# A change to a kernel

A Trainium2 kernel in raw Bass for eight cores. Each change is traced through the code before it is run; then its result is given, and at the end why.

## The inputs

From the reference program:

~~~python
D_MODEL = 2048
BATCH = 4
SEQ = 4096
DEPTH = 1
HEAD_DIM = 128
D_ATTN = D_MODEL // 2
N_ATTN_HEADS = D_ATTN // HEAD_DIM
D_GMLP = D_MODEL - D_ATTN
N_GMLP_HEADS = D_GMLP // HEAD_DIM
D_MIX = D_ATTN + D_GMLP
CHUNK = 128
Q_BLOCK = 128
D_FF = 4 * D_MODEL
EPS = 1e-6
def setup_inputs(seed: int = 0) -> dict:
    key = jax.random.key(seed)
    ks = jax.random.split(key, 20)
    L = DEPTH
    nrm = jax.random.normal
    x = nrm(ks[0], (BATCH, SEQ, D_MODEL), jnp.float32)
    norm_mix_g = 1.0 + 0.02 * nrm(ks[1], (L, D_MODEL), jnp.float32)
    w_qkv = nrm(ks[2], (L, D_MODEL, 3 * D_ATTN), jnp.float32) * D_MODEL ** -0.5
    w_f = nrm(ks[3], (L, D_MODEL, N_ATTN_HEADS), jnp.float32) * 0.1 * D_MODEL ** -0.5
    w_g = nrm(ks[4], (L, D_MODEL, 2 * D_GMLP), jnp.float32) * D_MODEL ** -0.5
    w_in = jnp.concatenate([w_qkv, w_f, w_g], axis=-1)
    b_f = jax.random.uniform(ks[5], (L, N_ATTN_HEADS), jnp.float32, 1.0, 5.0)
    gmlp_ln_g = 1.0 + 0.02 * nrm(ks[6], (L, D_GMLP), jnp.float32)
    gmlp_ln_b = 0.02 * nrm(ks[7], (L, D_GMLP), jnp.float32)
    w_s = nrm(ks[8], (L, N_GMLP_HEADS, CHUNK, CHUNK), jnp.float32) * CHUNK ** -0.5
    b_s = 1.0 + 0.1 * nrm(ks[9], (L, N_GMLP_HEADS, CHUNK), jnp.float32)
    attn_out_g = 1.0 + 0.02 * nrm(ks[10], (L, D_ATTN), jnp.float32)
    gmlp_out_g = 1.0 + 0.02 * nrm(ks[11], (L, D_GMLP), jnp.float32)
    w_out = nrm(ks[12], (L, D_MIX, D_MODEL), jnp.float32) * D_MIX ** -0.5
    norm_ffn_g = 1.0 + 0.02 * nrm(ks[13], (L, D_MODEL), jnp.float32)
    w_ff1 = nrm(ks[14], (L, D_MODEL, D_FF), jnp.float32) * D_MODEL ** -0.5
    w_ff2 = nrm(ks[15], (L, D_FF, D_MODEL), jnp.float32) * D_FF ** -0.5
    norm_final_g = 1.0 + 0.02 * nrm(ks[16], (D_MODEL,), jnp.float32)
    return {"x": x, "norm_mix_g": norm_mix_g, "w_in": w_in, "b_f": b_f,
            "gmlp_ln_g": gmlp_ln_g, "gmlp_ln_b": gmlp_ln_b, "w_s": w_s, "b_s": b_s,
            "attn_out_g": attn_out_g, "gmlp_out_g": gmlp_out_g, "w_out": w_out,
            "norm_ffn_g": norm_ffn_g, "w_ff1": w_ff1, "w_ff2": w_ff2,
            "norm_final_g": norm_final_g}
~~~

## The kernel

This version passes the check below. Parts that the changes do not touch are left out, as marked.

~~~python
import contextlib
import itertools
import numpy as np
import concourse.bass as bass
import concourse.mybir as mybir
from concourse.bass_utils import run_bass_kernel_spmd
F32 = mybir.dt.float32
BF16 = mybir.dt.bfloat16
U8 = mybir.dt.uint8
I32 = mybir.dt.int32
AF = mybir.ActivationFunctionType
ALU = mybir.AluOpType
# ... lines 13 to 15 left out
DM = 2048
NH = 8
DFF = 8192
NCH = 4
KC = DM // 128
DA = NH * 128
EC = 2 * NH
NOWN = NCH * 512
NTOT = 2 * NOWN
DIN = 5 * DA + NH
NT = 2 * NCH
NBLK = NTOT // 128
NDG = DM // 512
NFG = DFF // 2048
# ... lines 30 to 39 left out
        self.off = 0
        self.n = 0
    def alloc(self, name, shape, dtype):
        nb = (4 if dtype == F32 else 2) * int(np.prod(shape[1:]))
        off = (self.off + 31) // 32 * 32
        assert off + nb <= self.size, "SBUF arena overflow at %s: %d + %d > %d" % (name, off, nb, self.size)
        self.n += 1
        t = self.nc.alloc_sbuf_tensor_at("%s_%d" % (name, self.n), list(shape), dtype, offset=self.base + off)
        self.off = off + nb
        return t
class Chain:
    def __init__(self, e, sem):
        self.e, self.sem, self.n = e, sem, 0
    def did(self, ins):
        ins.then_inc(self.sem, 1)
        self.n += 1
    def settle(self):
        self.e.wait_ge(self.sem, self.n)
def build():
# ... lines 59 to 85 left out
    MTs = dscr("MTs", [EC, 128, NOWN])
# ... lines 87 to 98 left out
    for fg in range(NFG):
# ... lines 100 to 105 left out
    for fg in range(NFG):
# ... lines 107 to 113 left out
    def then_piece(name, by, upto, slot=None):
# ... lines 115 to 118 left out
        ring_order.append((name, slot, n_slot[slot], by, upto))
# ... lines 120 to 128 left out
    for tt in range(NCH):
        pieces_in_turn(["ff1_0_%d" % fq for fq in range(4)], "f1")
        for fg in range(NFG):
            if fg + 1 < NFG:
                pieces_in_turn(["ff1_%d_%d" % (fg + 1, fq) for fq in range(4)], "f1")
            if fg == NFG - 1 and tt + 1 < NCH:
                pieces_in_turn(out_names, "op")
            if fg == NFG - 1 and tt == NCH - 1:
# ... lines 137 to 145 left out
    def h2_banks(tt):
        return (0, 1) if tt == 0 else (4, 5)
    op_order = [by_block(tt == 0) for tt in range(NCH)]
    f2_order = [[by_block(tt == NCH - 1 and fg == NFG - 1) for fg in range(NFG)] for tt in range(NCH)]
    A = Arena(nc, 207 * 1024)
    ident_f = A.alloc("ident_f", [128, 128], F32)
    ident_b = A.alloc("ident_b", [128, 128], BF16)
# ... lines 153 to 157 left out
    g1col = A.alloc("g1col", [128, KC], F32)
    g2col = A.alloc("g2col", [128, KC], F32)
# ... lines 160 to 166 left out
    RR = A.alloc("RR", [128, 2, NOWN // 128], F32)
    RR0 = A.alloc("RR0", [128, 2, NOWN // 128], F32)
    rsA = A.alloc("rsA", [128, 32], F32)
# ... lines 170 to 175 stand in the diff
    hT = [A.alloc("hT%d" % i, [128, KC, 512], BF16) for i in range(4)]
    vst_off = A.off
    vst = A.alloc("vst", [128, NH, 4, 128], BF16)
# ... lines 179 to 186 stand in the diff
    xin_first = [A.alloc("xin_first%d" % i, [128, DM], F32) for i in range(2)]
    A.off = ut_end
    wsT = A.alloc("wsT", [128, NH, 128], BF16)
# ... lines 190 to 197 left out
    A.off = x_off
# ... lines 199 to 205 left out
    t1 = [A.alloc("t1_%d" % i, [128, 4, 128], F32) for i in range(2)]
    sqb = A.alloc("sqb", [128, 2, NH, 128], BF16)
    sq_end = A.off
    A.off = g_off
# ... lines 210 to 219 left out
    FH = A.alloc("FH", [128, 3, NH, NBLK // 2], BF16)
    NTB, NP = 3, 6
    g_end = A.off
    A.off = g_end
# ... lines 224 to 226 left out
    A.off = vst_off
    KT0 = [A.alloc("KT0_%d" % i, [128, 2, 512], BF16) for i in range(2)]
    V0 = [A.alloc("V0_%d" % i, [128, 2, 4, 128], BF16) for i in range(2)]
    A.off = ut_off + NH * 512 * 2
    Tb0 = [A.alloc("Tb0_%d" % i, [128, 512], F32) for i in range(NTB)]
    Lc0 = A.alloc("Lc0", [128, 512], F32)
    A.off = gv_off
    acc0 = [A.alloc("acc0_%d" % i, [128, 512], F32) for i in range(2)]
    an0 = [A.alloc("an0_%d" % i, [128, 512], F32) for i in range(2)]
    A.off = x_off
# ... lines 237 to 240 left out
    A.off = mark
# ... lines 242 to 249 left out
    A.off = hT_off
# ... lines 251 to 253 left out
    h2T = A.alloc("h2T", [128, KC, 512], BF16)
    A.off = h_off
# ... lines 256 to 264 left out
    A.off = gf_off
# ... lines 266 to 272 left out
    A.off = max(A.off, sq_end)
    rj_off = A.off
    junk2 = A.alloc("junk2", [128, DM], BF16)
    A.off = rj_off
    rtmp = [A.alloc("rtmp%d" % i, [128, 512], F32) for i in range(2)]
    st8 = A.alloc("st8", [128, 16], F32)
    A.off = at0_off
    xnb2 = [A.alloc("xnb2_%d" % i, [128, DM], BF16) for i in range(4)]
    A.off = at0_off
    ost_last = [A.alloc("ost_last%d" % i, [128, DM], F32) for i in range(2)]
    A.off = at1_off
    ost = [A.alloc("ost%d" % i, [128, DM], F32) for i in range(2)]
    A.off = at1_off
    wring.append(A.alloc("wring3", [128, 16, 512], BF16))
    A.off = x1_0_off
    wring.append(A.alloc("wring4", [128, 16, 512], BF16))
    KTu, Vu = [], []
    for i, off in enumerate((x1_0_off, x1_1_off)):
        A.off = off
# ... lines 292 to 303 left out
    ps = [nc.alloc_psum_tensor("ps%d" % i, [128, 512], F32) for i in range(8)]
    def psb(i):
        return ps[i][:].bitcast(BF16)
    PS_T, PS_R, PS_F = (0, 1), (2, 3, 4, 5), 6
# ... lines 308 to 317 left out
    for oi in range(NT):
# ... lines 319 to 323 left out
    for pi, t in q_order:
# ... lines 325 to 330 left out
        for pi in range(NPG):
# ... lines 332 to 343 left out
    PS_S, PS_O = ((0, 1), (2, 3)), ((6, 7), (4, 5))
# ... lines 345 to 381 left out
    for qi in range(NCH):
        banks = PS_S[min(qi, 1)]
        for k in range(n_steps(qi)):
            g = item_at(qi, k)
            if g is not None:
                s_no["S", g] = len(s_by)
                s_bank.append(banks[len(s_by) % len(banks)])
                s_by.append(("S", g + 1))
            u = unit_ending(qi, k - LAG)
            if u is not None:
                s_no["L", u] = len(s_by)
                s_bank.append(banks[len(s_by) % len(banks)])
                s_by.append(("L", u + 1))
    M_ALL = 2 * (NFG - 1) * 16 + 16
# ... lines 396 to 411 left out
    for tt in range(NCH - 1):
# ... lines 413 to 415 left out
    with contextlib.ExitStack() as es:
        def sem(name):
            return es.enter_context(nc.semaphore(name))
        s_cast = {name: sem("cast_" + name) for name in cast_order}
        s_const, s_gconst = sem("consts"), sem("gmlp_consts")
        s_w = {name: sem("w_" + name) for name in list(w_slot) + ["f"]}
        s_ring = [sem("ring%d" % i) for i in range(5)]
        s_x = [sem("xin%d" % i) for i in range(4)]
# ... lines 424 to 430 stand in the diff
        s_x1 = [sem("x1_%d" % i) for i in range(2)]
        s_out = [sem("out%d" % i) for i in range(2)]
        s_pool0, s_cst = sem("pool_consts"), sem("dve_consts")
        s_mm, s_f, s_tr = sem("group_done"), sem("f_done"), sem("transposed")
        s_mix, s_ssq = sem("mixed"), sem("ssq_done")
        s_evD, s_evA, s_fe, s_hT = sem("emptied_dve"), sem("emptied_act"), sem("f_emptied"), sem("hT_ready")
        s_sq, s_xn, s_dv = sem("x_squared"), sem("x_normed"), sem("dve_chain")
        s_vln, s_t1, s_gm, s_sqb, s_mw, s_ssqe = sem("vln"), sem("t1"), sem("gm"), sem("gm_squared"), sem("mst_written"), sem("ssq_emptied")
        s_lfe, s_lfl, s_cum, s_FH = sem("gate_exp"), sem("gate_log"), sem("gate_cum"), sem("FH_ready")
        s_ft, s_fsb = sem("F_transposed"), sem("F_copied")
        s_S, s_T, s_P, s_M, s_PV = sem("S"), sem("T"), sem("P"), sem("P_masked"), sem("PV")
        s_acc, s_sums, s_lnl = sem("P_added"), sem("sums"), sem("ln_sums")
        s_lc, s_an, s_pl, s_SQ, s_astw, s_ssqa = sem("Lc"), sem("an"), sem("pool_chain"), sem("SQ"), sem("ast"), sem("ssqa")
        s_RR = sem("RR")
        s_op, s_ope = sem("outproj"), sem("outproj_added")
# ... lines 446 to 451 stand in the diff
        N_SSQ = NCH * 4
        def projections_over(e):
# ... lines 454 to 458 left out
            e.wait_ge(s_mw, 2 * N_SSQ)
            e.wait_ge(s_ssqe, 2)
# ... lines 461 to 467 stand in the diff
                tt, b = ORDER[n // 4], n % 4
                src, r0 = (x_own, tt * 512) if tt < NCH else (x_ext, (tt - NCH) * 512)
                if n >= 6:
                    e.wait_ge(s_xn, n - 1)
                elif n >= 4:
# ... lines 473 to 476 left out
            for dst, src in ((par[:, 0:1], par_d[:]), (g1col[:], g1col_d[:]), (g2col[:], g2col_d[:]), (gacol[:], gacol_d[:]),
                             (ggcol[:], ggcol_d[:]), (bfb[:], bf_d[0:1, :].partition_broadcast(128)), (wsTf[:], wsT_d[:])):
                e.dma_start(out=dst, in_=src).then_inc(s_const, 16)
            for n in range(4, 4 * NT):
# ... lines 481 to 483 left out
            def fill_ring(upto):
                while ring[0] < min(upto, len(ring_order)):
                    name, slot, n, by, until = ring_order[ring[0]]
                    e.wait_ge(s_cast[name], 16)
                    if slot in last:
                        e.wait_ge(s_done[last[slot][0]], last[slot][1])
                    elif slot == 4:
                        e.wait_ge(s_fo, 4 * (NCH - 1))
                    else:
                        e.wait_ge(s_mm, use_done(*under[slot]))
                    e.dma_start(out=wring[slot][:], in_=pieces[name][0][:]).then_inc(s_ring[slot], 16)
                    last[slot] = (by, until)
                    ring[0] += 1
# ... lines 497 to 506 left out
                e.dma_start(out=values(u)[:, :, 0:4 * (qi + 1), :], in_=Vs[h].rearrange("p (x s) d -> p x s d", x=2)[:, :, 0:4 * (qi + 1), :]).then_inc(s_uv[i], 16)
            def load_merged(tt):
# ... lines 509 to 518 stand in the diff
                e.dma_start(out=x1b[tt % 2][:], in_=x_own[tt * 512:(tt + 1) * 512, :].rearrange("(b p) d -> p b d", p=128)).then_inc(s_x1[tt % 2], 16)
            def load_gfin(tt):
                n = tile_items[tt + 1][0] + tile_items[tt + 1][1]
# ... lines 522 to 527 left out
            e.wait_ge(s_xn, 4 * NT)
            e.wait_ge(s_tr, 8 * NT)
            e.wait_ge(s_vst, 16 * NT)
            for i in range(NPG):
                e.wait_ge(s_kst[i], 16 * (NT + 1))
# ... lines 533 to 544 left out
            fill_ring(2)
            load_merged(0)
            fill_ring(4)
# ... lines 548 to 550 left out
            pos = 4
            for tt in range(NCH):
                nxt = tt + 1 < NCH
                m0, m1 = m_range(tt)
                fill_ring(pos + 2)
                for m in range(M_ALL):
                    if nxt and tt >= 1 and m == m0 - 4:
                        load_unit(NH * (tt + 1))
                        load_unit(NH * (tt + 1) + 1)
                    if m % 4 == 3:
                        fill_ring(pos + m // 4 + 3)
                    for u in units_through[tt, m] if nxt else ():
                        if (u + 2) // NH == tt + 1:
                            load_unit(u + 2)
                    if nxt and m == m1 + 1:
                        load_x1(tt + 1)
                        load_gfin(tt)
                    if nxt and m == m1 + 4:
# ... lines 569 to 575 stand in the diff
            for i in range(2):
                e.wait_ge(s_out[i], 16 * (2 * NCH))
        @block.tensor
        def _(e):
# ... lines 580 to 588 left out
            def x_transpose(oi, b, half):
                n = 8 * oi + 2 * b + half
                e.wait_ge(s_xn, 4 * oi + b + 1)
                if n >= 2:
                    e.wait_ge(s_hT, n - 1)
                for c in range(8):
                    k = half * 8 + c
                    ins = e.transpose(out=psb(PS_T[half])[:, c * 128:(c + 1) * 128], in_=xnb[b][:, k * 128:(k + 1) * 128], identity=ident_b[:])
                ins.then_inc(s_tr, 1)
            def by_feature(kind, t, pi, j, hTt, i=None):
                n = use_no[kind, t, pi, j]
                name = "%s%d" % (kind, pi)
                e.wait_ge(s_w[name], 16)
                bank_free(n)
                for c in range(KC):
                    ins = e.matmul(ps[PS_R[n % 4]][:], lhsT=W[w_slot[name]][:, c, j * 128:(j + 1) * 128], rhs=hTt[:, c, :], start=(c == 0), stop=(c == KC - 1))
                    if c == KC - 1:
                        ins.then_inc(s_mm, 1)
# ... lines 607 to 609 left out
            def by_token(kind, t, pi, b, hTt):
                n = use_no[kind, t, pi, b]
                name = "%s%d" % (kind, pi)
                e.wait_ge(s_w[name], 16)
                bank_free(n)
                for c in range(KC):
                    ins = e.matmul(ps[PS_R[n % 4]][:], lhsT=hTt[:, c, b * 128:(b + 1) * 128], rhs=W[w_slot[name]][:, c, :], start=(c == 0), stop=(c == KC - 1))
                ins.then_inc(s_mm, 1)
            def mix(g):
                e.wait_ge(s_vln, g + 1)
                for hh in range(2):
                    bank = 7 if hh == 0 else PS_F
                    if g >= 1:
                        e.wait_ge(s_t1, 2 * (g - 1) + hh + 1)
                    else:
                        e.wait_ge(s_an, NH)
                    for j in range(4):
                        h = hh * 4 + j
                        ins = e.matmul(ps[bank][:, j * 128:(j + 1) * 128], lhsT=vln[g % 2][:, h * 128:(h + 1) * 128], rhs=wsT[:, h, :], start=True, stop=True)
                    ins.then_inc(s_mix, 1)
            def gm_squares(g):
# ... lines 631 to 633 left out
                for h in range(NH):
                    ins = e.matmul(ps[sq_bank(g)][:, g:g + 1], lhsT=sqb[:, g % 2, h, :], rhs=ones_b[:, 0:1], start=(h == 0), stop=(h == NH - 1))
                ins.then_inc(s_ssq, 1)
# ... lines 637 to 679 left out
            def attn_squares(qi):
                e.wait_ge(s_SQ, qi + 1)
                for b in range(4):
                    ins = e.matmul(ps[PS_S[min(qi, 1)][0]][:, b:b + 1], lhsT=SQ[min(qi, 1)][:, b * 128:(b + 1) * 128], rhs=ones_f[:, 0:1], start=True, stop=True)
                ins.then_inc(s_ssqa, 1)
# ... lines 685 to 687 left out
            for oi in range(NT):
                hTt = hT[oi % 4]
                e.wait_ge(s_hT, 8 * (oi + 1))
# ... lines 691 to 698 left out
                else:
                    e.wait_ge(s_fe, oi)
                for b in range(4):
                    for c in range(KC):
                        ins = e.matmul(ps[PS_F][:, b * NH:(b + 1) * NH], lhsT=hTt[:, c, b * 128:(b + 1) * 128], rhs=Wf[:, c, :],
                                       start=(c == 0), stop=(c == KC - 1))
                ins.then_inc(s_f, 1)
            for i, ((pi, t), j) in enumerate(itertools.product(q_order, range(4))):
                if i == 8:
                    e.wait_ge(s_fsb, 1)
                by_feature("q", t, pi, j, hT[t], i)
                if i == 3:
                    e.wait_ge(s_lfl, 1)
                    e.wait_ge(s_hT, 8 * NT)
                    e.matmul(ps[0][:, 0:NBLK * NH], lhsT=tri_f[:], rhs=LF[:].rearrange("p s h -> p (s h)"), start=True, stop=True).then_inc(s_cum, 1)
                    e.matmul(ps[1][:, 0:NBLK * NH], lhsT=ones_f[:], rhs=LF[:].rearrange("p s h -> p (s h)"), start=True, stop=True).then_inc(s_cum, 1)
                if i == 6:
                    e.wait_ge(s_FH, 1)
                    for x in range(3):
                        ins = e.matmul(ps[1][:, 256:384], lhsT=FH[:, x].rearrange("p h b -> p (h b)"), rhs=ident_b[:], start=(x == 0), stop=(x == 2))
                    ins.then_inc(s_ft, 1)
            for i in range(8):
                by_feature("u", 0, i // 4, i % 4, hT[0])
                if i == 4:
                    attn_squares(0)
            for g in range(N_SSQ):
                t, b = g // 4, g % 4
                for pi in range(NPG):
                    by_token("z", t, pi, b, hT[t])
                if t + 1 < NCH:
                    for i in (2 * b, 2 * b + 1):
                        by_feature("u", t + 1, i // 4, i % 4, hT[t + 1])
# ... lines 731 to 734 left out
            def outproj(tt):
# ... lines 736 to 742 left out
                for i, (dg, b) in enumerate(op_order[tt]):
# ... lines 744 to 751 left out
                    for c in range(NH):
                        ins = e.matmul(ps[pg][:], lhsT=mT[:, NH + c, b * 128:(b + 1) * 128], rhs=slot[dg][:, NH + c, 0:512], start=(c == 0), stop=(c == NH - 1))
                    ins.then_inc(s_op, 1)
                    if tt == 0 and i == 1:
                        mix(N_SSQ - 1)
                        gm_squares(N_SSQ - 2)
# ... lines 758 to 775 stand in the diff
                    for k in steps_at(tt, m, c // 5 - 1):
                        attn_step(tt + 1, k)
                if c == 15 and tt + 1 < NCH and m == M_ALL - 4:
                    attn_squares(tt + 1)
            def ff1(tt, fg, m0):
                if fg == 0:
                    e.wait_ge(s_h2T, 8 * (tt + 1))
                    e.wait_ge(s_ope, 16 * (tt + 1))
                for fq in range(4):
                    slot = piece()
                    for j in range(4):
                        n = (tt * NFG + fg) * 16 + fq * 4 + j
                        if n >= 2:
                            e.wait_ge(s_relu, n - 1)
                        for c in range(KC):
                            ins = e.matmul(ps[n % 2][:], lhsT=slot[:, c, j * 128:(j + 1) * 128], rhs=h2T[:, c, :], start=(c == 0), stop=(c == KC - 1))
                            if c == KC - 1:
                                ins.then_inc(s_f1, 1)
                            beside(tt, m0 + fq * 4 + j, c)
            def ff2(tt, fg, m0):
                e.wait_ge(s_aT, (tt * NFG + fg + 1) * 16)
                slot = {}
                for i, (dg, b) in enumerate(f2_order[tt][fg]):
                    n = (tt * NFG + fg) * 16 + i
# ... lines 800 to 802 left out
                        e.wait_ge(s_f2e, n - 1)
                    for c in range(16):
                        ins = e.matmul(ps[6 + n % 2][:], lhsT=aT[fg % 2][:, c, b * 128:(b + 1) * 128], rhs=slot[dg][:, c, 0:512], start=(c == 0), stop=(c == 15))
# ... lines 806 to 818 stand in the diff
                    if fg + 1 < NFG:
                        ff1(tt, fg + 1, 16 + 32 * fg)
                    if fg == NFG - 1 and tt + 1 < NCH:
# ... lines 822 to 824 left out
        def _(e):
            def x_square(oi, b):
                n = 4 * oi + b
                e.wait_ge(s_x_of[n], 16 * xin_load[n])
                if n >= 1:
                    e.wait_ge(s_sq, n)
                e.activation(out=junk[:], in_=xin_at[n][:], func=AF.Square, accum_out=st4[:, b:b + 1]).then_inc(s_sq, 1)
            n_kst = [0]
            def store_kst(dst, tile, pi):
# ... lines 834 to 836 left out
                e.dma_start(out=dst[pi * 4:(pi + 1) * 4, :, tile * 512:(tile + 1) * 512].rearrange("h p t -> p h t"), in_=kst[n % 2][:]).then_inc(s_kst[n % 2], 16)
            def from_bank(kind, t, pi, b, out, func):
                n = use_no[kind, t, pi, b]
# ... lines 840 to 842 left out
            def gm_square(g):
                if g >= 2:
                    e.wait_ge(s_ssq, g - 1)
                for hh in range(2):
                    e.wait_ge(s_gm, 2 * g + hh + 1)
                    e.activation(out=sqb[:, g % 2, hh * 4:(hh + 1) * 4, :], in_=t1[hh][:], func=AF.Square).then_inc(s_sqb, 1)
# ... lines 849 to 875 left out
            def unit_store(u):
                qi, h = u // NH, u % NH
                e.wait_ge(s_astw, u + 1)
# ... lines 879 to 890 stand in the diff
                else:
                    e.wait_ge(s_cst, 7)
# ... lines 893 to 900 stand in the diff
            e.activation(out=fe[:], in_=fe[:], func=AF.Ln, bias=1.0).then_inc(s_lfe, 1)
            for i in range(4 * len(q_order)):
                for j in range(3):
# ... lines 904 to 909 left out
            def u_gelu(t, i):
                if t == 1 and i == 0:
                    e.wait_ge(s_an, NH)
                if t >= 2 and i == 0:
                    e.wait_ge(s_gm, 8 * (t - 1))
# ... lines 915 to 921 stand in the diff
            e.wait_ge(s_astw, NH)
            e.wait_ge(s_sums, NH)
            for g in range(N_SSQ):
# ... lines 925 to 927 left out
                for pi in range(NPG):
                    from_bank("z", t, pi, b, gv[g % 2][:, pi * 512:(pi + 1) * 512], GELU)
# ... lines 930 to 953 left out
            def relu(tt, fg, m0):
# ... lines 955 to 958 left out
                for i in range(16):
                    if tt >= 1 and fg == 0 and 1 <= i <= 4:
                        out_store(tt - 1, i - 1)
                    n = (tt * NFG + fg) * 16 + i
# ... lines 963 to 969 left out
            def final_square(tt, b):
                e.wait_ge(s_f2e, 64 * tt + 48 + f2_order[tt][NFG - 1].index((NDG - 1, b)) + 1)
                if b >= 1:
                    e.wait_ge(s_fs, 4 * tt + b)
                elif tt + 1 < NCH:
# ... lines 975 to 983 left out
            for tt in range(NCH):
                for fg in range(NFG):
# ... lines 986 to 997 left out
        def _(e):
            own = Chain(e, s_dv)
            def rsqrt(dst, src, n, last):
# ... lines 1001 to 1003 left out
                own.did(e.tensor_scalar(out=dst.bitcast(I32), in0=ta.bitcast(I32), scalar1=-1.0, scalar2=float(0x5f3759df), op0=ALU.mult, op1=ALU.add))
                own.settle()
                for i in range(3):
                    own.did(e.tensor_tensor(out=tb, in0=dst, in1=dst, op=ALU.mult))
                    own.settle()
                    own.did(e.tensor_tensor(out=tb, in0=tb, in1=src, op=ALU.mult))
                    own.settle()
                    own.did(e.tensor_scalar(out=tb, in0=tb, scalar1=-0.5, scalar2=1.5, op0=ALU.mult, op1=ALU.add))
                    own.settle()
                    ins = e.tensor_tensor(out=dst, in0=dst, in1=tb, op=ALU.mult)
                    if i == 2 and last is not None:
                        ins.then_inc(last, 1)
                    else:
                        own.did(ins)
                        own.settle()
            def x_norm(oi, b):
                n = 4 * oi + b
                e.wait_ge(s_sq, n + 1)
                own.did(e.tensor_scalar(out=st4[:, b:b + 1], in0=st4[:, b:b + 1], scalar1=1.0 / DM, scalar2=EPS, op0=ALU.mult, op1=ALU.add))
                own.settle()
                rsqrt(st4[:, 4 + b:5 + b], st4[:, b:b + 1], 1, None)
# ... lines 1025 to 1037 stand in the diff
                n_kst[0] += 1
                if k >= 2 and j == 0:
                    e.wait_ge(s_kst[k % 2], 16 * (k // 2))
                n = use_no[kind, t, pi, j]
                e.wait_ge(s_mm, n + 1)
                e.tensor_copy(out=kst[k % 2][:, j, :], in_=ps[PS_R[n % 4]][:]).then_inc(s_evD, 1)
            def attn_step(qi, k):
                g = item_at(qi, k)
                if g is not None:
# ... lines 1047 to 1053 left out
                    e.scalar_tensor_tensor(out=Tb[late(u)][g % NTB][:, 0:N], in0=ps[s_bank[s_no["S", g]]][:, 0:N], scalar=SCALE, in1=Fqb[late(u)][u % 2][:, c0:c0 + N],
                                           op0=ALU.mult, op1=ALU.add).then_inc(s_T, 1)
# ... lines 1056 to 1061 left out
                if u is not None:
# ... lines 1063 to 1066 left out
                    e.tensor_tensor(out=an[late(u)][u % 2][:], in0=ps[PS_O[late(u)][u % 2]][:], in1=Lc[late(u)][:], op=ALU.mult).then_inc(s_an, 1)
            def attn_scale(qi):
                e.wait_ge(s_ssqa, qi + 1)
                src = RR0[:, 0, qi * 4:(qi + 1) * 4]
                own.did(e.tensor_scalar(out=src, in0=ps[PS_S[min(qi, 1)][0]][:, 0:4], scalar1=1.0 / DA, scalar2=EPS, op0=ALU.mult, op1=ALU.add))
# ... lines 1072 to 1074 left out
            e.tensor_copy(out=ident_b[:], in_=ident_f[:]).then_inc(s_cst, 1)
            e.tensor_copy(out=ones_b[:], in_=ones_f[:]).then_inc(s_cst, 1)
            e.tensor_scalar(out=tri_b[:], in0=tri_f[:], scalar1=3.0e38, scalar2=None, op0=ALU.mult).then_inc(s_cst, 1)
            e.memset(SSQ[:], 0.0).then_inc(s_cst, 1)
            for b in range(2):
                x_norm(0, b)
            e.wait_ge(s_const, 112)
            e.tensor_scalar(out=par[:, 1:2], in0=par[:, 0:1], scalar1=-1.0, scalar2=1.0, op0=ALU.mult, op1=ALU.add).then_inc(s_cst, 1)
            e.tensor_scalar(out=par[:, 2:3], in0=par[:, 0:1], scalar1=-1.0, scalar2=BIG, op0=ALU.add, op1=ALU.mult).then_inc(s_cst, 1)
            e.tensor_tensor(out=wsT[:], in0=wsTf[:], in1=tri_f[:].unsqueeze(1).to_broadcast([128, NH, 128]), op=ALU.mult).then_inc(s_cst, 1)
# ... lines 1085 to 1099 stand in the diff
            def gates():
                own.did(e.memset(Wc[:, :, 0, :], 0.0))
                own.did(e.memset(RUN[:, 0, :], 0.0))
# ... lines 1103 to 1118 left out
                own.did(e.scalar_tensor_tensor(out=BASE[:, 0:NCH, :], in0=CT[:, NCH:2 * NCH, :], scalar=par[:, 0:1], in1=RUN[:], op0=ALU.mult, op1=ALU.add))
                own.did(e.scalar_tensor_tensor(out=BASE[:, NCH:2 * NCH, :], in0=CT[:, 0:NCH, :], scalar=par[:, 1:2], in1=RUN[:], op0=ALU.mult, op1=ALU.add))
                own.settle()
                own.did(e.tensor_tensor(out=OFF[:], in0=Wc[:], in1=BASE[:].unsqueeze(2).to_broadcast([128, 2 * NCH, 4, NH]), op=ALU.add))
                own.settle()
                own.did(e.scalar_tensor_tensor(out=NEGF[:].rearrange("p s h -> p (s h)"), in0=ps[0][:, 0:NBLK * NH], scalar=-1.0,
                                               in1=OFF[:].rearrange("p c j h -> p (c j h)"), op0=ALU.mult, op1=ALU.subtract))
                own.settle()
                own.did(e.tensor_scalar(out=FTM[:], in0=NEGF[:, 0:NBLK // 2, :], scalar1=-1.0, scalar2=None, op0=ALU.mult))
# ... lines 1128 to 1143 left out
            def q_from_bank(i):
                pi, t = q_order[i // 4]
                to_kst("q", t, pi, i % 4)
                if i == 1:
                    e.wait_ge(s_lfe, 2)
                    e.tensor_scalar(out=LF[:].rearrange("p s h -> p (s h)"), in0=fe[:], scalar1=-1.0, scalar2=None, op0=ALU.mult).then_inc(s_lfl, 1)
# ... lines 1150 to 1162 left out
            def layernorm(g):
                t, b, gi = g // 4, g % 4, g % 2
                for pi in range(NPG):
                    e.wait_ge(s_evA, use_cnt[use_no["z", t, pi, b]])
                    own.did(e.bn_stats(out=bnst[:, pi, :], in_=gv[gi][:, pi * 512:(pi + 1) * 512]))
# ... lines 1168 to 1170 left out
                own.did(e.scalar_tensor_tensor(out=gv[gi][:], in0=gv[gi][:], scalar=bnag[:, 0:1], in1=lng_b[:], op0=ALU.subtract, op1=ALU.mult))
# ... lines 1172 to 1175 left out
                    e.wait_ge(s_mix, 2 * (g - 1))
                e.scalar_tensor_tensor(out=vln[gi][:], in0=gv[gi][:], scalar=bnag[:, 3:4], in1=lnb_b[:], op0=ALU.mult, op1=ALU.add).then_inc(s_vln, 1)
            def gate_u(g):
# ... lines 1179 to 1186 stand in the diff
                    bank = 7 if hh == 0 else PS_F
                    e.wait_ge(s_mix, 2 * g + hh + 1)
                    if g >= 1:
                        e.wait_ge(s_sqb, 2 * (g - 1) + hh + 1)
                        e.wait_ge(s_mw, 2 * (g - 1) + hh + 1)
                    e.tensor_tensor(out=t1[hh][:], in0=ps[bank][:].rearrange("p (j t) -> p j t", j=4), in1=bsb[:, hh * 4:(hh + 1) * 4, :],
                                    op=ALU.add).then_inc(s_t1, 1)
                for hh in range(2):
                    e.wait_ge(s_t1, 2 * g + hh + 1)
# ... lines 1196 to 1202 stand in the diff
            def gm_scale(g0, g1):
                e.wait_ge(s_ssq, g1)
                e.tensor_scalar(out=RR0[:, 1, g0:g1], in0=ps[sq_bank(g0)][:, g0:g1], scalar1=1.0 / DA, scalar2=EPS, op0=ALU.mult, op1=ALU.add).then_inc(s_ssqe, 1)
# ... lines 1206 to 1216 left out
            def outproj_add(tt):
# ... lines 1218 to 1220 left out
                for i, (dg, b) in enumerate(op_order[tt]):
# ... lines 1222 to 1225 left out
                    e.wait_ge(s_op, n + 1)
                    own.did(e.scalar_tensor_tensor(out=xs, in0=ps[pa][:], scalar=RR[:, 0, bi:bi + 1], in1=xs, op0=ALU.mult, op1=ALU.add))
                    own.settle()
                    e.scalar_tensor_tensor(out=xs, in0=ps[pg][:], scalar=RR[:, 1, bi:bi + 1], in1=xs, op0=ALU.mult, op1=ALU.add).then_inc(s_ope, 1)
# ... lines 1230 to 1233 left out
                    if tt == 0 and b >= 1:
# ... lines 1235 to 1238 left out
                        if b >= 2 and dg >= 2:
                            h2T_from_psum(0, b - 2, dg - 2)
            def x1_scale(tt, b, n):
                e.wait_ge(s_h2s, 4 * tt + b + n)
                own.did(e.tensor_scalar(out=st8[:, b:b + n], in0=st8[:, b:b + n], scalar1=1.0 / DM, scalar2=EPS, op0=ALU.mult, op1=ALU.add))
                own.settle()
                rsqrt(st8[:, 4 + b:4 + b + n], st8[:, b:b + n], n, None)
            def x1_norm(tt, b):
                if b == 0 and tt >= 1:
                    e.wait_ge(s_f2, (tt * NFG - 1) * 16)
                e.tensor_scalar(out=xnb2[b][:], in0=x1b[tt % 2][:, b, :], scalar1=st8[:, 4 + b:5 + b], scalar2=None, op0=ALU.mult).then_inc(s_h2n, 1)
            def h2T_from_psum(tt, b, half):
                e.wait_ge(s_tr2, 8 * tt + 2 * b + half + 1)
# ... lines 1252 to 1257 stand in the diff
                e.tensor_tensor(out=aT[fg % 2][:, i, :], in0=rtmp[n % 2][:], in1=rtmp[n % 2][:], op=ALU.mult).then_inc(s_aT, 1)
            def squares(tt, fg, m0):
                if fg == 1 and tt >= 1:
                    for i in range(2):
                        e.wait_ge(s_out[i], 16 * 2 * tt)
                if fg >= 2:
                    e.wait_ge(s_f2, (tt * NFG + fg - 1) * 16)
# ... lines 1265 to 1273 left out
            def ff2_add(tt, fg, m0):
                x1 = x1b[tt % 2]
                for i, (dg, b) in enumerate(f2_order[tt][fg]):
                    n = (tt * NFG + fg) * 16 + i
# ... lines 1278 to 1283 left out
                        attn_scale(tt + 1)
                    if fg == NFG - 1 and tt + 1 < NCH:
                        if i == 0:
# ... lines 1287 to 1294 stand in the diff
                        elif dg == 1:
                            final_out(tt, b - 1)
            def final_scale(tt, b, n):
                e.wait_ge(s_fs, 4 * tt + b + n)
                own.did(e.tensor_scalar(out=st8[:, 8 + b:8 + b + n], in0=st8[:, 8 + b:8 + b + n], scalar1=1.0 / DM, scalar2=EPS, op0=ALU.mult, op1=ALU.add))
                own.settle()
                rsqrt(st8[:, 12 + b:12 + b + n], st8[:, 8 + b:8 + b + n], n, None)
            def final_out(tt, b):
# ... lines 1303 to 1307 left out
                e.scalar_tensor_tensor(out=out_stage(tt, b)[:], in0=x1b[tt % 2][:, b, :], scalar=st8[:, 12 + b:13 + b], in1=gfin_b[:], op0=ALU.mult,
                                       op1=ALU.mult).then_inc(s_fo, 1)
            outproj_add(0)
            for half in range(2):
                h2T_from_psum(0, 2, half)
            x1_scale(0, 3, 1)
            x1_norm(0, 3)
            for half in range(2):
                h2T_from_psum(0, 3, half)
            for tt in range(NCH):
                squares(tt, 0, 0)
                for fg in range(NFG):
                    if fg + 1 < NFG:
                        squares(tt, fg + 1, 16 + 32 * fg)
                    if fg == NFG - 1 and tt + 1 < NCH:
# ... lines 1323 to 1329 left out
        def _(e):
# ... lines 1331 to 1378 left out
            def unit_out(u):
# ... lines 1380 to 1386 left out
                else:
                    chain.did(e.tensor_tensor(out=sq[:], in0=a[:], in1=a[:], op=ALU.mult))
                    chain.settle()
                    ins = e.tensor_tensor(out=squares[:], in0=squares[:], in1=sq[:], op=ALU.add)
                    if h == NH - 1:
                        ins.then_inc(s_SQ, 1)
# ... lines 1393 to 1396 left out
                e.tensor_scalar(out=ast[late(u)][u % 2][:], in0=a[:], scalar1=gacol[:, h:h + 1], scalar2=1.0, op0=ALU.mult, op1=ALU.mult).then_inc(s_astw, 1)
# ... lines 1398 to 1420 left out
def make_in_maps(x, norm_mix_g, w_in, b_f, gmlp_ln_g, gmlp_ln_b, w_s, b_s, attn_out_g, gmlp_out_g, w_out,
# ... lines 1422 to 1424 left out
    col = lambda v, n: f(np.asarray(v).reshape(n, 128).T)
# ... lines 1426 to 1460 left out
~~~

## The check

Each version is built for the chip and then run in the instruction-level simulator with its race detector on. The run must end, and the outputs must be finite and agree with the reference within bounds. A version can fail by a data race, a semaphore race, a deadlock, NaN or inf, wrong values, a read of memory that it has not written, or a refusal by the build. The simulator fills memory that was never written with NaN and refuses most reads of bytes that still belong to an earlier tile.

## Change 1, to the kernel above

~~~diff
--- before.py
+++ after.py
@@ -170,6 +170,7 @@
     rsB = A.alloc("rsB", [128, 32], F32)
     mark = A.off
     W = [A.alloc("W%d" % i, [128, KC, 512], BF16) for i in range(4)]
+    kst_off = A.off
     kst = [A.alloc("kst%d" % i, [128, 4, 512], BF16) for i in range(2)]
     Wf = A.alloc("Wf", [128, KC, NH], BF16)
     hT_off = A.off
@@ -179,8 +180,11 @@
     A.off = vst_off
     wsTf = A.alloc("wsTf", [128, NH, 128], F32)
     A.off = vst_off
-    mst = A.alloc("mst", [128, NH, 512], BF16)
+    mst = [A.alloc("mst0", [128, NH, 512], BF16)]
     ut_off = A.off
+    A.off = kst_off
+    mst.append(A.alloc("mst1", [128, NH, 512], BF16))
+    A.off = ut_off
     uT = [A.alloc("uT%d" % i, [128, NH, 512], BF16) for i in range(2)]
     ut_end = A.off
     A.off = ut_off
@@ -424,7 +428,7 @@
         s_x_of = [s_x[n] if n < 4 else s_x[n % 2] for n in range(4 * NT)]
         s_kst = [sem("kst%d" % i) for i in range(2)]
         s_Fd = sem("F_stored")
-        s_vst, s_mst = sem("vst"), sem("mst")
+        s_vst, s_mst = sem("vst"), [sem("mst%d" % i) for i in range(2)]
         s_uk, s_uv, s_uq, s_uf = [[sem("unit_%s%d" % (k, i)) for i in range(2)] for k in ("k", "v", "q", "f")]
         s_ast = [sem("ast_out%d" % i) for i in range(2)]
         s_gfin, s_mT = sem("gfin"), sem("mT")
@@ -446,6 +450,7 @@
         s_f1, s_relu, s_aT = sem("ff1"), sem("relu"), sem("aT")
         s_f2, s_f2e = sem("ff2"), sem("ff2_added")
         s_h2s, s_h2n, s_tr2, s_h2T = sem("x1_squared"), sem("x1_normed"), sem("x1_transposed"), sem("h2T")
+        s_h2d = [sem("x1_turned%d" % b) for b in range(4)]
         s_fs, s_fo = sem("final_squared"), sem("final_out")
         block = es.enter_context(nc.Block())
         s_done = {"op": s_op, "f1": s_f1, "f2": s_f2}
@@ -461,7 +466,8 @@
             for i in range(2):
                 e.wait_ge(s_kst[i], 16 * (NT + NCH))
             e.wait_ge(s_vst, 16 * NT)
-            e.wait_ge(s_mst, 16 * NCH)
+            for i in range(2):
+                e.wait_ge(s_mst[i], 16 * NCH // 2)
         @block.sync
         def _(e):
             def load_x(n):
@@ -509,10 +515,15 @@
                 if tt >= 1:
                     e.wait_ge(s_f1, 64 * tt)
                 else:
-                    e.wait_ge(s_mst, 16)
+                    e.wait_ge(s_mst[0], 16)
                 for i in range(2):
                     e.wait_ge(s_ast[i], 16 * (NH // 2) * (tt + 1))
                 e.dma_start(out=mT[:], in_=MTs[:, :, tt * 512:(tt + 1) * 512].rearrange("c p t -> p c t")).then_inc(s_mT, 16)
+            def turn_x1(tt, b):
+                e.wait_ge(s_h2n, 4 * tt + b + 1)
+                if b == 0:
+                    e.wait_ge(s_op, 16 * (tt + 1))
+                e.dma_start(out=h2T[:, :, b * 128:(b + 1) * 128], in_=xnb2[b][:], transpose=True).then_inc(s_h2d[b], 16)
             def load_x1(tt):
                 if tt >= 1:
                     e.wait_ge(s_PV, unit_last[NH * (tt + 1) - 1] + 1)
@@ -569,7 +580,9 @@
                         load_merged(tt + 1)
                 pos += M_ALL // 4
                 if nxt:
-                    fill_ring(pos + 4)
+                    fill_ring(pos + 7)
+                    for b in range(4):
+                        turn_x1(tt + 1, b)
                     pos += 4
                 pos += 4
             fill_ring(len(ring_order))
@@ -758,18 +771,18 @@
                     if tt == 0 and i == 4:
                         gm_squares(N_SSQ - 1)
                     if tt == 0 and dg == NDG - 1 and b >= 1:
-                        x1_transpose(0, b - 1, 0)
-                        x1_transpose(0, b - 1, 1)
-            def x1_transpose(tt, b, half):
-                n = 8 * tt + 2 * b + half
-                e.wait_ge(s_h2n, 4 * tt + b + 1)
+                        x1_transpose(b - 1, 0)
+                        x1_transpose(b - 1, 1)
+            def x1_transpose(b, half):
+                n = 2 * b + half
+                e.wait_ge(s_h2n, b + 1)
                 if n >= 2:
                     e.wait_ge(s_h2T, n - 1)
                 elif n == 0:
                     e.wait_ge(s_ssqe, 2)
                 for c in range(8):
                     k = half * 8 + c
-                    ins = e.transpose(out=psb(h2_banks(tt)[half])[:, c * 128:(c + 1) * 128], in_=xnb2[b][:, k * 128:(k + 1) * 128], identity=ident_b[:])
+                    ins = e.transpose(out=psb(half)[:, c * 128:(c + 1) * 128], in_=xnb2[b][:, k * 128:(k + 1) * 128], identity=ident_b[:])
                 ins.then_inc(s_tr2, 1)
             def beside(tt, m, c):
                 if c in (5, 10, 15):
@@ -806,13 +819,11 @@
                         if c == 15:
                             ins.then_inc(s_f2, 1)
                         beside(tt, m0 + i, c)
-                    if fg == NFG - 1 and tt + 1 < NCH and 4 <= i < 12:
-                        x1_transpose(tt + 1, (i - 4) // 2, (i - 4) % 2)
             mix(N_SSQ - 2)
             gm_squares(N_SSQ - 3)
             outproj(0)
-            x1_transpose(0, 3, 0)
-            x1_transpose(0, 3, 1)
+            x1_transpose(3, 0)
+            x1_transpose(3, 1)
             for tt in range(NCH):
                 ff1(tt, 0, 0)
                 for fg in range(NFG):
@@ -879,12 +890,12 @@
                 e.dma_start(out=MTs[h, :, qi * 512:(qi + 1) * 512], in_=ast[late(u)][u % 2][:]).then_inc(s_ast[u % 2], 16)
             for b in range(4):
                 x_square(0, b)
+            x_square(1, 0)
             for oi, tt in enumerate(ORDER):
                 nxt = oi + 1 < NT
                 for pi in range(NPG):
                     if nxt:
-                        x_square(oi + 1, 2 * pi)
-                        x_square(oi + 1, 2 * pi + 1)
+                        x_square(oi + 1, 1 + pi)
                     store_kst(KTs, tt, pi)
                 if oi >= 1:
                     e.wait_ge(s_vst, 16 * oi)
@@ -893,8 +904,12 @@
                 for pi in range(NPG):
                     for b in range(4):
                         from_bank("v", oi, pi, b, vst[:, pi * 4:(pi + 1) * 4, b, :], AF.Copy)
+                        if nxt and pi == 0 and b == 2:
+                            x_square(oi + 1, 3)
                 e.wait_ge(s_evA, use_cnt[use_no["v", oi, NPG - 1, 3]])
                 e.dma_start(out=Vs[:, :, tt * 4:(tt + 1) * 4, :].rearrange("h p b d -> p h b d"), in_=vst[:]).then_inc(s_vst, 16)
+                if oi + 2 < NT:
+                    x_square(oi + 2, 0)
             e.wait_ge(s_fe, NT)
             e.activation(out=fe[:], in_=LF[:].rearrange("p s h -> p (s h)"), func=AF.Exp, scale=-1.0).then_inc(s_lfe, 1)
             e.wait_ge(s_lfe, 1)
@@ -915,7 +930,7 @@
                 from_bank("u", t, i // 4, i % 4, uT[t % 2][:, i, :], GELU)
             def gm_store(t):
                 e.wait_ge(s_mw, 8 * (t + 1))
-                e.dma_start(out=MTs[NH:2 * NH, :, t * 512:(t + 1) * 512].rearrange("h p t -> p h t"), in_=mst[:]).then_inc(s_mst, 16)
+                e.dma_start(out=MTs[NH:2 * NH, :, t * 512:(t + 1) * 512].rearrange("h p t -> p h t"), in_=mst[t % 2][:]).then_inc(s_mst[t % 2], 16)
             e.wait_ge(s_xn, 4)
             for i in range(8):
                 u_gelu(0, i)
@@ -1025,13 +1040,13 @@
                 if oi >= 1:
                     e.wait_ge(s_tr, 8 * (oi - 1) + 2 * b + 2)
                 e.tensor_scalar(out=xnb[b][:], in0=xin_at[n][:], scalar1=st4[:, 4 + b:5 + b], scalar2=None, op0=ALU.mult).then_inc(s_xn, 1)
-            def hT_from_psum(oi):
-                for b in range(4):
-                    for half in range(2):
-                        e.wait_ge(s_tr, 8 * oi + 2 * b + half + 1)
-                        e.tensor_tensor(out=hT[oi % 4][:, half * 8:half * 8 + 8, b * 128:(b + 1) * 128],
-                                        in0=psb(PS_T[half])[:, 0:1024].rearrange("p (c t) -> p c t", c=8),
-                                        in1=g1col[:, half * 8:half * 8 + 8].unsqueeze(2).to_broadcast([128, 8, 128]), op=ALU.mult).then_inc(s_hT, 1)
+            def hT_from_psum(oi, halves):
+                for i in halves:
+                    b, half = i // 2, i % 2
+                    e.wait_ge(s_tr, 8 * oi + i + 1)
+                    e.tensor_tensor(out=hT[oi % 4][:, half * 8:half * 8 + 8, b * 128:(b + 1) * 128],
+                                    in0=psb(PS_T[half])[:, 0:1024].rearrange("p (c t) -> p c t", c=8),
+                                    in1=g1col[:, half * 8:half * 8 + 8].unsqueeze(2).to_broadcast([128, 8, 128]), op=ALU.mult).then_inc(s_hT, 1)
             n_kst = [0]
             def to_kst(kind, t, pi, j):
                 k = n_kst[0] // 4
@@ -1085,15 +1100,20 @@
             e.wait_ge(s_cst, 7)
             for b in range(2, 4):
                 x_norm(0, b)
-            hT_from_psum(0)
+            hT_from_psum(0, range(8))
+            x_norm(1, 0)
             for oi, tt in enumerate(ORDER):
                 nxt = oi + 1 < NT
                 for i in range(8):
                     to_kst("k", oi, i // 4, i % 4)
-                    if nxt and i % 2 == 1:
-                        x_norm(oi + 1, i // 2)
+                    if nxt and i in (3, 6):
+                        x_norm(oi + 1, i // 3)
                 if nxt:
-                    hT_from_psum(oi + 1)
+                    hT_from_psum(oi + 1, range(3))
+                    x_norm(oi + 1, 3)
+                    hT_from_psum(oi + 1, range(3, 8))
+                if oi + 2 < NT:
+                    x_norm(oi + 2, 0)
                 e.wait_ge(s_f, oi + 1)
                 e.tensor_tensor(out=LF[:, tt * 4:(tt + 1) * 4, :], in0=ps[PS_F][:, 0:4 * NH].rearrange("p (b h) -> p b h", b=4),
                                 in1=bfb[:].unsqueeze(1).to_broadcast([128, 4, NH]), op=ALU.add).then_inc(s_fe, 1)
@@ -1179,8 +1199,11 @@
                 t, b = g // 4, g % 4
                 if b == 0:
                     e.wait_ge(s_evA, use_cnt[use_no["u", t, NPG - 1, 3]])
-                    if t >= 1:
-                        e.wait_ge(s_mst, 16 * t)
+                    if t >= 2:
+                        e.wait_ge(s_mst[t % 2], 16 * (t // 2))
+                    elif t == 1:
+                        for i in range(2):
+                            e.wait_ge(s_kst[i], 16 * (NT + NCH))
                     else:
                         e.wait_ge(s_vst, 16 * NT)
                 for hh in range(2):
@@ -1196,7 +1219,7 @@
                     e.tensor_tensor(out=t1[hh][:], in0=t1[hh][:], in1=uT[t % 2][:, hh * 4:(hh + 1) * 4, b * 128:(b + 1) * 128], op=ALU.mult).then_inc(s_gm, 1)
                 for hh in range(2):
                     e.wait_ge(s_gm, 2 * g + hh + 1)
-                    e.tensor_tensor(out=mst[:, hh * 4:(hh + 1) * 4, b * 128:(b + 1) * 128], in0=t1[hh][:],
+                    e.tensor_tensor(out=mst[t % 2][:, hh * 4:(hh + 1) * 4, b * 128:(b + 1) * 128], in0=t1[hh][:],
                                     in1=ggcol[:, hh * 4:(hh + 1) * 4].unsqueeze(2).to_broadcast([128, 4, 128]), op=ALU.mult).then_inc(s_mw, 1)
             e.wait_ge(s_gconst, 48)
             e.wait_ge(s_Fd, 16)
@@ -1252,6 +1275,10 @@
                 e.tensor_tensor(out=h2T[:, half * 8:half * 8 + 8, b * 128:(b + 1) * 128],
                                 in0=psb(h2_banks(tt)[half])[:, 0:1024].rearrange("p (c t) -> p c t", c=8),
                                 in1=g2col[:, half * 8:half * 8 + 8].unsqueeze(2).to_broadcast([128, 8, 128]), op=ALU.mult).then_inc(s_h2T, 1)
+            def h2T_scale(tt, b):
+                e.wait_ge(s_h2d[b], 16 * tt)
+                col = h2T[:, :, b * 128:(b + 1) * 128]
+                e.tensor_tensor(out=col, in0=col, in1=g2col[:].unsqueeze(2).to_broadcast([128, KC, 128]), op=ALU.mult).then_inc(s_h2T, 2)
             def square(tt, fg, i):
                 n = (tt * NFG + fg) * 16 + i
                 e.wait_ge(s_relu, n + 1)
@@ -1287,8 +1314,8 @@
                             x1_scale(tt + 1, 0, 4)
                         elif i < 5:
                             x1_norm(tt + 1, i - 1)
-                        elif i < 13:
-                            h2T_from_psum(tt + 1, (i - 5) // 2, (i - 5) % 2)
+                        elif i in (7, 9, 11, 13):
+                            h2T_scale(tt + 1, (i - 7) // 2)
                     if fg == NFG - 1 and tt == NCH - 1 and b >= 1:
                         if dg == 0:
                             final_scale(tt, b - 1, 1)
~~~

### Trace

1. Hunks in order.
   - `kst_off` is recorded.
   - `mst` becomes two tiles: mst0 at `vst_off`, mst1 at `kst_off`.
   - `s_mst` becomes two semaphores, and `s_h2d[0..3]` is new.
   - `projections_over` waits on both `s_mst`.
   - `load_merged(0)` waits on `s_mst[0]`.
   - `turn_x1` is a new transposing DMA from xnb2[b] to h2T on the sync queue, placed after `fill_ring(pos + 7)`.
   - PE `x1_transpose` is kept for tile 0 only.
   - `x_square` and `x_norm` are reordered, and `hT_from_psum` takes ranges.
   - `gate_u` gets new waits.
   - `h2T_scale` replaces `h2T_from_psum` for tiles 1..3.

2. Space. kst is 2 tiles of 4·512·2 = 4096 B, or 8192 B together. mst1 is 8·512·2 = 8192 B and covers exactly those two, not Wf. `A.off = ut_off` then restores the old layout, so nothing grows.

3. Does a kst store still read the bytes when mst1 is first written? kst fills are 8 tiles × 2 for K plus 8 q entries = 24, so 12 per buffer, which is NT + NCH. At t == 1, `gate_u` runs `e.wait_ge(s_kst[i], 16 * (NT + NCH))` for both, so every store has landed. Vector itself made the fills and has none left. For t = 2 the wait is `s_mst[0]` ≥ 16 (store 0), for t = 3 `s_mst[1]` ≥ 16 (store 1). The final values are 32 each, and `16 * NCH // 2` = 32. Store 2 cannot be issued before Vector has passed its wait on store 0, so neither value can be met by the wrong store.

4. Does a later tile occupy the kst bytes while mst1 is live? The allocations after `A.off = mark` are left out, so the owner cannot be named. `projections_over` waits for the kst stores, `s_mw` and both `s_mst`. `load_merged(0)` needs only MTs tile 0, and `s_mst[0]` ≥ 16 can first be met by store 0. No printed line puts an early writer there.

5. Square order on ScalarE: n = 0..3, 4; then in oi = 0: 5, 6, 7 (after v group (0,2)), 8. A middle trip oi = 3 gives 17, 18, 19, 20. At oi = 6 it gives 29, 30, 31, and `oi + 2 < NT` stops the next. The sequence stays consecutive, so `wait_ge(s_sq, n)` holds. Vector's norms run 0..3, 4, then 5 at i = 3 and 6 at i = 6 (i // 3 = 1, 2), then 7 after three evacuations, then 8. This matches `s_xn`.

6. st4 column 0 is now rewritten sooner: can `x_square(oi + 2, 0)` overtake `x_norm(oi + 1, 0)`? For n ≥ 6 `load_x` waits `s_xn >= n - 1`. For n = 8 that is 7, so norm 4 has finished before the data lands that square 8 awaits. For n = 4 the load's wait stands in a left-out line. With n = 4 reusing one of the first buffers, a wait on an early norm has to be there; its value cannot be read.

7. Deadlock through x_square(oi+1, 3)? It follows v group 2 on ScalarE, so PE must reach that group before needing norm 3. `x_transpose(oi+1, 3, ...)` waits for that norm. PE's interleaving is in lines 691 to 698, left out. The split `range(3)`, norm 3, `range(3, 8)` fits one half-transpose per v group, in which block 3 comes only with groups 6 and 7. Were all transposes ahead of V, the kernel would stop; no printed line shows that. The loads themselves do not block: n = 4(oi+1)+3 needs norm (oi+1, 1), done at i = 3, and n = 4(oi+2) needs norm (oi+1, 2), done at i = 6.

8. xnb reuse: `x_norm(oi+2, 0)` waits `s_tr` ≥ 8(oi+1)+2. It stands after all eight evacuations of tile oi+1, which need 8(oi+1)+8, so this wait is already met.

9. `turn_x1` ordering. Is h2T still being read by ff1(tt-1)? The b == 0 turn waits `s_op` ≥ 16(tt+1), all of outproj(tt). The Trainium skill's TensorE page says matmuls start and complete in program order, and ff1 of the last fg was issued before that outproj, as it was queued ahead. The later turns follow on the same sync program. xnb2[b] is complete by `s_h2n` ≥ 4tt+b+1.

10. xnb2 shares aT[0]: could `square(tt+1, 0, i)` overwrite it under the DMA? Vector executes four `h2T_scale` calls at i = 7, 9, 11, 13, each waiting on its own `s_h2d[b]` ≥ 16·tt (16, 32, 48 for tiles 1, 2, 3), before the next `squares`. So the reads have ended. One semaphore per block also respects the DMA page's warning about shared completion counts.

11. Sync cycle? Per tile the ring takes 28 pieces, then 4 out pieces, then 4 of the last ff2. `fill_ring(pos + 7)` issues the out pieces and ff2 pieces 0..2. Their slots free as ff2(tt, 2) ends and outproj(tt+1) advances, which needs no later sync work. The norms come at i = 1..4, and with a dg-major order i = 4 needs only ff2 piece 1. The `by_block` body is left out; its True form serves the b-ordered finals. All turns can then be issued before piece 3, needed from i = 12. Vector's wait at i = 7 therefore meets an issued turn, and the remaining fill follows. The old `pos + 4` would have stopped here; +7 is what avoids it.

12. Counts. Tile 0 gives 8 increments of `s_h2T`. Later tiles give 4 × `then_inc(s_h2T, 2)` = 8, so `8 * (tt + 1)` is met. The skill overview lists compute increments as 1; whether 2 is refused is not settled by a printed line.

13. Values and legality of the transpose. Source is 2-byte [128, 2048], destination SBUF [128, 16, 128], issued from SP (HWDGE), with 128 partitions and column starts at multiples of 256 B. This satisfies the DMA page's table. The natural mapping is feature c·128+p to [p, c], as PE did; how the builder maps a 3-D output is not printed. All transposes use one queue, so the two-stream corruption does not arise. Scaling in place adds one bf16 rounding, which is small. g2col broadcast [128, 16, 128] matches `col`.

14. Removed PE work: the tile-1..3 writes to banks 4 and 5 disappear with their `s_tr2` and `s_h2T` waits. ff1 keeps its own `s_h2T` wait, and `x1_transpose` on tile 0 keeps banks 0 and 1 through `psb(half)`.

15. Weighing. No printed line leads to a certain fault. The riskiest access is the DMA into h2T and its read of xnb2, closed by `s_op`, `s_h2n` and `s_h2d[b]`. Remaining doubts are the builder's treatment of the 3-D transpose and the increment of 2, then the hidden PE interleaving. The forecast is a pass.

Verdict before the run: it passes the check (chance of passing: 73 in 100).

### Result

The version passed the check.

## Why change 1 passed

A near version failed with a data race:

~~~text
RaceCondition: Single-core race (core 0)
WRITE(Wf_27_69) without proper synchronization with prior op READ(xin_first0_38_80) which is Activation instruction #3, but this WRITE is only synchronized with Activation instructions through #0. The current op is SDMA packets on SWDGE queue 0 (qPoolDynamic) engines 0,1,2,3,4,5,6,7,8,9,10,11,12,13,14,15 (#4 on engine 0).
Prior Instruction I-19329 : ACT Activation out=[dt.bfloat16@junk_46_88_set:[[2048, 128], [1, 2048]], dt.float32@st4_41_83_set+2:[[8, 128], [1, 1]]] in=[dt.float32@xin_first0_38_80_set:[[2048, 128], [1, 2048]], 0, 1, 0] func=ActivationFunctionType.Square  update:S[x_squared]++1
[cut]
~~~

From that version to this one:

~~~diff
--- before.py
+++ after.py
@@ -182,7 +182,8 @@
     A.off = vst_off
     mst = [A.alloc("mst0", [128, NH, 512], BF16)]
+    ut_off = A.off
     A.off = kst_off
     mst.append(A.alloc("mst1", [128, NH, 512], BF16))
-    ut_off = A.off
+    A.off = ut_off
     uT = [A.alloc("uT%d" % i, [128, NH, 512], BF16) for i in range(2)]
     ut_end = A.off
~~~

The easiest place to break is the allocation of `mst1`. Moving `A.off` to `kst_off` puts it over the two `kst` tiles (8192 B in all), and the cursor ends at `kst_off` + 8192, the first byte of `Wf`. `uT` and `xin_first` take their address from `ut_off`. Here `ut_off = A.off` is read right after `mst0`, and `A.off = ut_off` follows `mst1`, so both stay where they were.

The near version read `ut_off` after `mst1`. `xin_first0` (2048 F32, 8192 B) then started on `Wf` (16·8·2 = 256 B) and ran 7936 B into `hT[0]`. The message names this pair: the SWDGE write of `Wf_27_69` against the ACT Square that reads `xin_first0_38_80` and writes `st4` column 2, which is `x_square(0, 2)`. Nothing ordered the load after that read, because the tiles had been apart. The rule comes from the code and the message: tiles placed by an arena cursor can share bytes when the cursor is saved at the wrong point.

The other sharing, `mst1` over `kst`, is closed by `e.wait_ge(s_kst[i], 16 * (NT + NCH))` at `t == 1`: 24 fills, 12 stores per buffer.

The trace in hindsight. The deciding step is 2: `A.off = ut_off` restores the old layout, and 2·4096 = 8192 B stops short of `Wf`. Step 3 closes the sharing of `kst` and `mst1`.

Step 13 is false in "Scaling in place adds one bf16 rounding": the PE path also moved bf16 `xnb2` and rounded once when writing `h2T`, so none is added.

Steps 4, 6, 7, 9 and 11 leaned on left-out lines: the owner after `mark`, the load wait for n = 4, PE's interleaving, the place of `outproj` and `by_block`. The pass settles for the simulator that the 3-D transpose and `then_inc(s_h2T, 2)` are accepted and that the ring order does not stall. On a chip these are not run.

To carry over. When a new tile is placed by moving an arena cursor back over an old one, check where the cursor stands at every offset saved after it (here `ut_off` had to be read before the move to `kst_off`, and the cursor put back), then list which tiles hang from that offset.
